# A change to a kernel

A Trainium2 kernel in raw Bass. Each change is traced through the code before it is run; then its result is given, and at the end why.

## The inputs

From the reference program:

~~~python
D_MODEL = 1024
BATCH = 1
SEQ = 512
DEPTH = 1
CHUNK = 64
N_META = 16
LEAD_PAD = 112
QBLOCK = 128
MIX_WIDTH = D_MODEL
RET_HEADS = 4
RET_DIM = MIX_WIDTH // 2 // RET_HEADS
DSA_HEADS = 8
DSA_OUT_DIM = MIX_WIDTH // 2 // DSA_HEADS
DSA_KV_DIM = 128
DSA_QK_DIM = DSA_KV_DIM
IDX_HEADS = 8
IDX_DIM = 64
DSA_TOPK_MAX = 256
ROPE_THETA = 10000.0
PEER_HEADS = 8
PEER_NKEYS = 128
PEER_N_EXPERTS = PEER_NKEYS * PEER_NKEYS
PEER_KEY_DIM = 256
PEER_TOPK = 16
PEER_BLOCK = 128
EPS = 1e-6
NEG = -1e30
SPLIT_SIZES = (RET_HEADS * RET_DIM,) * 4 + (DSA_HEADS * DSA_QK_DIM, DSA_KV_DIM, DSA_KV_DIM,
                                            IDX_HEADS * IDX_DIM, IDX_DIM, IDX_HEADS)
IN_WIDTH = sum(SPLIT_SIZES)
kernel_name = "hybrid_retention_dsa_peer_meta"
_drawn_inputs = setup_inputs
def setup_inputs(seed: int = 0) -> dict:
    key = jax.random.key(seed)
    ks = jax.random.split(key, 12)
    f32 = jnp.float32
    x = jax.random.normal(ks[0], (BATCH, SEQ, D_MODEL), f32)
    meta_tokens = jax.random.normal(ks[1], (N_META, D_MODEL), f32)
    norm_mix = 1.0 + 0.02 * jax.random.normal(ks[2], (DEPTH, D_MODEL), f32)
    w_in = jax.random.normal(ks[3], (DEPTH, D_MODEL, IN_WIDTH), f32) * D_MODEL ** -0.5
    w_uv = jax.random.normal(ks[4], (DEPTH, DSA_HEADS, DSA_KV_DIM, DSA_OUT_DIM), f32) * DSA_KV_DIM ** -0.5
    w_out = jax.random.normal(ks[5], (DEPTH, MIX_WIDTH, D_MODEL), f32) * MIX_WIDTH ** -0.5
    norm_ffn = 1.0 + 0.02 * jax.random.normal(ks[6], (DEPTH, D_MODEL), f32)
    peer_wq = jax.random.normal(ks[7], (DEPTH, D_MODEL, PEER_HEADS, PEER_KEY_DIM), f32) * D_MODEL ** -0.5
    peer_subkeys = jax.random.normal(ks[8], (DEPTH, PEER_HEADS, 2, PEER_NKEYS, PEER_KEY_DIM // 2), f32) * (PEER_KEY_DIM // 2) ** -0.5
    peer_u = jax.random.normal(ks[9], (DEPTH, PEER_N_EXPERTS, D_MODEL), f32) * D_MODEL ** -0.5
    peer_v = jax.random.normal(ks[10], (DEPTH, PEER_N_EXPERTS, D_MODEL), f32) * PEER_HEADS ** -0.5
    norm_final = 1.0 + 0.02 * jax.random.normal(ks[11], (D_MODEL,), f32)
    return {"x": x, "meta_tokens": meta_tokens, "norm_mix": norm_mix, "w_in": w_in,
            "w_uv": w_uv, "w_out": w_out, "norm_ffn": norm_ffn, "peer_wq": peer_wq,
            "peer_subkeys": peer_subkeys, "peer_u": peer_u, "peer_v": peer_v,
            "norm_final": norm_final}
def setup_inputs(seed=0):
    import zlib
    import numpy as np
    out = dict(_drawn_inputs(seed))
    spreads = {}
    factors = {}
    for name, (base, spread) in spreads.items():
        noise = np.random.default_rng([zlib.crc32(name.encode()), seed]).standard_normal(out[name].shape)
        drawn = base * np.exp(spread * noise) if base else spread * noise
        out[name] = __import__('jax').numpy.asarray(drawn.astype(out[name].dtype))
    for name, factor in factors.items():
        out[name] = (out[name] * factor).astype(out[name].dtype)
    return out
~~~

## The kernel

This version passes the check below. Parts that the changes do not touch are left out, as marked.

~~~python
from contextlib import ExitStack
import numpy as np
import concourse.bass as bass
from concourse import mybir
P = 128
D = 1024
KT = D // P
META = 16
FRAMES = 512
NB = FRAMES // P
ROWS = META + FRAMES
CHUNK = 64
RET_HEADS, RET_DIM = 4, 128
DSA_HEADS, DSA_DIM, DSA_OUT = 8, 128, 64
IDX_HEADS, IDX_DIM = 8, 64
TOPK = min(256, FRAMES // 4)
# ... lines 17 to 21 left out
MIX = RET_HEADS * RET_DIM
# ... lines 23 to 52 left out
WQ_RING = 3
ZERO_STORES = P // ZERO_ROWS
def tables():
    f = np.float32
    pos = np.concatenate([np.arange(META, ROWS), np.arange(META)]).astype(f)
    out = {}
    for name, d in (("rope128", RET_DIM), ("rope64", IDX_DIM)):
# ... lines 60 to 65 left out
        t[:META, NB] = full[FRAMES:]
        out[name] = t
    gamma = 1.0 - 2.0 ** (-5.0 - np.arange(RET_HEADS))
    m = np.arange(P)[:, None]
    n = np.arange(FRAMES)[None, :]
    seen = (m // CHUNK) <= (n // CHUNK)
    decay = np.zeros((P, RET_HEADS, FRAMES), f)
    decay_meta = np.zeros((META, RET_HEADS, FRAMES), f)
    for h in range(RET_HEADS):
        decay[:, h] = np.where(seen, gamma[h] ** np.abs(n - m), 0.0) * RET_DIM ** -0.5
        decay_meta[:, h] = gamma[h] ** (n + META - np.arange(META)[:, None]) * RET_DIM ** -0.5
    out["decay"] = decay
    out["decay_meta"] = decay_meta
    out["ident"] = np.eye(P, dtype=f)
    out["iota"] = np.tile(np.arange(P, dtype=f), (P, 1))
    return out
def program(nc, io):
    with ExitStack() as ctx:
        in_phase, lasting = [], []
        def sem(name):
            in_phase.append(nc.alloc_semaphore(name))
            return in_phase[-1]
# ... lines 88 to 94 left out
        def sb(name, shape, dt=F32, c=None, side=None):
            return (c or ctx).enter_context(nc.sbuf_tensor(name, shape, dt, side=side))
        def sb_high(name, shape, dt=F32, c=None):
            return sb(name, shape, dt, c, "right")
        ident = sb("ident", [P, P])
        iota = sb("iota", [P, P])
        psum = ctx.enter_context(nc.psum_tensor("psum", [P, 8, 512], F32))
# ... lines 102 to 105 left out
        base = dict(nc=nc, io=io, sem=sem, sb=sb, psum=psum, ident=ident, iota=iota, gates_d=gates_d, acts_d=acts_d, acts_s=acts_s)
        with ExitStack() as rows_ctx:
# ... lines 108 to 110 left out
            high = ExitStack()
            stream = ExitStack()
            ret = dict(
                rq_t=sb_high("rq_t", [P, RET_HEADS, FRAMES], c=high),
                rk_t=sb_high("rk_t", [P, RET_HEADS, ROWS], c=high),
                rv=sb_high("rv", [P, NB + 1, 512], c=high),
            )
            st = dict(
                dq_t=sb("dq_t", [P, DSA_HEADS, FRAMES], c=stream),
                dk_t=sb("dk_t", [P, ROWS], c=stream),
                dv=sb("dv", [P, NB + 1, DSA_DIM], c=stream),
                bias=sb("sel_bias", [P, NB, ROWS], c=stream),
                gate=sb("gate", [P, NB, 512], c=stream),
            )
            st.update(rq_t=ret["rq_t"], rk_t=ret["rk_t"], rv=ret["rv"])
            with ExitStack() as c2:
                hi = sb("h_hi", [P, KT, ROWS], F32R, c=c2)
                lo = sb("h_lo", [P, KT, ROWS], F32R, c=c2)
                ws = WeightStream(c2, "in", sem, sb)
                with ExitStack() as c3:
                    normed_inputs(c3, hi, lo, mixed, st, ws, **base)
                with ExitStack() as c3:
                    project(c3, hi, lo, st, mixed, ws, **base)
            free_semaphores()
            ret["decay"] = sb_high("decay", [P, RET_HEADS, FRAMES], c=high)
            ret["decay_m"] = sb_high("decay_m", [META, RET_HEADS, FRAMES], c=high)
            ret["ret_scores"] = sb_high("ret_scores", [P, 2, NB + 1, FRAMES], c=high)
            heads = NB * DSA_HEADS
            ab = dict(
                sums=sb("ret_sums", [P, RET_HEADS, FRAMES], c=stream),
                stats=sb("ret_stats", [P, RET_HEADS, NB, 6], c=stream),
                moments=sb("ret_moments", [P, RET_HEADS, NB, 2], c=stream),
                rstd=sb("ret_rstd", [P, RET_HEADS, NB], c=stream),
                var=sb("ret_var", [P, RET_HEADS, NB], c=stream),
                ret_step=sb("ret_step", [P, RET_HEADS, NB], c=stream),
                masked=sb("att_masked", [P, 3, ROWS], c=stream),
                probs=sb("att_probs", [P, 3, ROWS], c=stream),
                probs_t=sb("att_probs_t", [P, 2, NB, P], c=stream),
                meta_probs=sb("att_meta_probs", [P, 2, P], c=stream),
                meta_t=sb("att_meta_t", [P, P], c=stream),
# ... lines 151 to 157 stand in the diff
                shift=sb("att_shift", [P, heads], c=stream),
                total=sb("att_total", [P, heads], c=stream),
                inv=sb("att_inv", [P, heads], c=stream),
                g_row=sb("g_ffn_row", [P, D], c=stream),
                mean=sb("ffn_mean", [P, NB], c=stream),
                rstd_f=sb("ffn_rstd", [P, NB], c=stream),
                step=sb("ffn_step", [P, NB], c=stream),
            )
            ss = sb("ss_ffn", [P, NB, 2], c=stream)
            high.close()
            high = ExitStack()
            x_hi = sb_high("x_hi", [P, KT, FRAMES], F32R, c=high)
            x_lo = sb_high("x_lo", [P, KT, FRAMES], F32R, c=high)
            ws_out = WeightStream(stream, "out", sem, sb)
            stream.close()
            h2 = mixed
            with ExitStack() as c:
                ut = UpTiles(high, "u", lasting_sem, sb_high, psum, (6, 7))
# ... lines 176 to 180 left out
                with ExitStack() as c3:
                    wq = TileStream(c3, "wq", lasting_sem, sb, psum, (0, 1), WQ_RING, WQ_RING)
                    mix_rows(ab, st, ret, mixed, x_hi, x_lo, ws_out, ss, wq, ut, g_row_d=g_row_d, **base)
                    with ExitStack() as c4:
                        route(c4, x_hi, x_lo, places, expert, gates, zeroed, wq, ut, **base)
                high.close()
                g_final = sb_high("g_final", [P, D], c=c)
                g_final_in = lasting_sem("g_final_in")
                with ExitStack() as c2:
                    dn = DownTiles(c2, sb, sb_high)
                    experts(c2, x_hi, x_lo, h2, places, expert, gates, zeroed, ut, dn, ss_final, rstd_final, g_final, g_final_in, **base)
            nc.clear_and_free_semaphores(in_phase + lasting)
def normed_inputs(c, hi, lo, mixed, st, ws, **base):
    nc, io, sem, sb, psum = (base[x] for x in ("nc", "io", "sem", "sb", "psum"))
    ident, iota = base["ident"], base["iota"]
    spare = st["gate"][0:META].rearrange("p b n -> p (b n)")
    xm, xmn = spare[:, 0:D], spare[:, D:2 * D]
    pads = (st["rv"][:, 0], st["dv"][:, 0])
    xn = sb("xn_mix", [P, NB, D], c=c)
    gcol = sb("gcol_mix", [P, KT], c=c)
    mt = sb("mt_mix", [P, KT, META], c=c)
# ... lines 202 to 208 left out
    meta_in = sem("meta_rows_in")
# ... lines 210 to 221 left out
    GROUPS = (slice(0, 3), slice(3, NB + 1))
    EARLY_TURNS, LATE_TURNS = 20, 4
    with nc.Block() as block:
        @block.sync
        def _(sp):
            sp.dma_start(ident[:], io["ident"]).then_inc(ident_in, 16)
            sp.dma_start(xm, io["meta_tokens"]).then_inc(meta_in, 16)
# ... lines 229 to 245 left out
        def _(dve):
# ... lines 247 to 256 left out
            nc.vector.tensor_scalar(xmn, xm, rstd[0:META, 0:1], None, ALU.mult).then_inc(scaled, 1)
# ... lines 258 to 261 left out
            nc.vector.tensor_tensor(mt[:], psum[:, META_BANK, 0:KT * META].rearrange("p (k m) -> p k m", m=META),
                                    gcol[:].unsqueeze(2).broadcast_to([P, KT, META]), ALU.mult).then_inc(mt_done, 1)
            dve.wait_ge(mt_done, 1)
            nc.vector.tensor_copy(hi[:, :, 0:META], mt[:]).then_inc(mt_done, 1)
            dve.wait_ge(mt_done, 2)
            nc.vector.tensor_tensor(lo[:, :, 0:META], mt[:], hi[:, :, 0:META].bitcast(F32), ALU.subtract).then_inc(mt_done, 1)
# ... lines 268 to 270 left out
            for k in range(KT):
                dve.wait_ge(hi_done, k + 1)
                nc.vector.scalar_tensor_tensor(
                    out=lo[:, k, META:ROWS], in0=psum[:, k, :], scalar=gcol[:, k:k + 1],
                    in1=hi[:, k, META:ROWS].bitcast(F32), op0=ALU.mult, op1=ALU.subtract).then_inc(lo_done, 1)
        @block.scalar
        def _(act):
# ... lines 278 to 285 left out
            load_root_table(nc, sb, c, "mix", ident)
            act.wait_ge(ss_init, 1)
            act.wait_ge(meta_in, 16)
            nc.scalar.activation(xmn, xm, ACT.Square, accum_out=ss[0:META, 0:1]).then_inc(squared, 1)
# ... lines 290 to 341 left out
    def __init__(self, c, name, sem, sb, ring=WRING):
        self.ring = ring
        self.raw = sb("raw_" + name, [P, RAWRING, 512], c=c)
# ... lines 345 to 350 left out
def load_unit(sp, ws, u, pieces):
# ... lines 352 to 354 left out
    for src in pieces:
        w = src.shape[1]
        sp.dma_start(ws.raw[:, u % RAWRING, at:at + w], src).then_inc(ws.loaded[u % RAWRING], 16)
        at += w
def split_hi(nc, act, ws, u, loads, w):
# ... lines 360 to 362 left out
    nc.scalar.activation(ws.hi[:, u % ws.ring, 0:w], ws.raw[:, u % RAWRING, 0:w], ACT.Copy).then_inc(ws.hi_done, 1)
# ... lines 364 to 385 left out
def project(c, hi, lo, st, mixed, ws, nc, io, sem, sb, psum, ident, **_):
# ... lines 387 to 454 left out
    with nc.Block() as block:
        @block.sync
        def _(sp):
            sp.dma_start(rope128[:], io["rope128"]).then_inc(tables_in, 16)
            sp.dma_start(rope64[:], io["rope64"]).then_inc(tables_in, 16)
            for u in range(KT, len(units)):
                load_unit(sp, ws, u, in_unit(io, u))
                if u == len(units) // 2:
                    sp.dma_start(mixed[:, NB - 1, 0:FRAMES], io["decay"][:, 0]).then_inc(first_decay_in, 16)
                    sp.dma_start(mixed[0:META, NB - 1, FRAMES:2 * FRAMES], io["decay_meta"][:, 0]).then_inc(first_decay_in, 16)
# ... lines 465 to 517 left out
        def dve_rotate(dve, i):
# ... lines 519 to 524 left out
            for src, heads, w, table, dst in rope_parts(name, b):
# ... lines 526 to 534 left out
                else:
                    cos = table[0:r, b, 0].unsqueeze(1).unsqueeze(1).broadcast_to([r, heads, 2, half])
                    nc.vector.tensor_tensor(tc, x, cos, ALU.mult)
                    for t in range(2):
                        sin = table[0:r, b, 1 + t].unsqueeze(1).broadcast_to([r, heads, half])
# ... lines 540 to 612 left out
        def _(act):
            def copy_turned(i):
# ... lines 615 to 619 left out
                col = META + b * P if b < NB else 0
                if name == "misc":
                    nc.scalar.activation(st["dk_t"][:, col:col + r], bank[:, 0:r], ACT.Copy)
                    nc.scalar.activation(ik_t[:, col:col + r], bank[:, P:P + r], ACT.Copy).then_inc(turned_copied, 1)
                    return
                v = bank.rearrange("p (h n) -> p h n", n=P)[:, :, 0:r]
                if name == "rk":
                    dst = st["rk_t"][:, :, col:col + r]
                else:
                    tile, h0 = {"iq": (iq_t, 0), "dq0": (st["dq_t"], 0), "dq1": (st["dq_t"], 4), "rq": (st["rq_t"], 0)}[name]
                    dst = tile[:, h0:h0 + 4, b * P:(b + 1) * P]
                nc.scalar.activation(dst, v, ACT.Copy).then_inc(turned_copied, 1)
            def copy_plain(i):
# ... lines 633 to 636 left out
                if name == "rg":
                    nc.scalar.activation(st["gate"][:, b], bank, ACT.Silu).then_inc(copied, 1)
                elif name == "rv":
                    nc.scalar.activation(st["rv"][0:r, slot], bank[0:r], ACT.Copy).then_inc(copied, 1)
                else:
                    act.wait_ge(cos_done, nrot[i] + 1)
                    if b < NB:
                        nc.scalar.activation(iw[:, b], bank[:, 256 + IDX_DIM:MISC_W], ACT.Copy,
                                             scale=float(IDX_HEADS ** -0.5 * IDX_DIM ** -0.5))
                    nc.scalar.activation(st["dv"][0:r, slot], bank[0:r, P:2 * P], ACT.Copy).then_inc(copied, 1)
# ... lines 647 to 669 left out
def refine_rstd(nc, dve, refined, n, rstd, var, step):
# ... lines 671 to 675 left out
    nc.vector.tensor_tensor(step, step, var, ALU.mult).then_inc(refined, 1)
    dve.wait_ge(refined, at + 3)
    nc.vector.tensor_scalar(step, step, -0.5, 1.5, ALU.mult, ALU.add).then_inc(refined, 1)
    dve.wait_ge(refined, at + 4)
    nc.vector.tensor_tensor(rstd, rstd, step, ALU.mult).then_inc(refined, 1)
    dve.wait_ge(refined, at + 5)
def mix_rows(ab, st, ret, mixed, x_hi, x_lo, ws, ss, wq, ut, nc, io, sem, sb, psum, ident, g_row_d, **_):
# ... lines 683 to 689 stand in the diff
    mean, rstd_f = ab["mean"], ab["rstd_f"]
    raw_rows = ws.raw[:].rearrange("p r n -> p (r n)").rearrange("p (r d) -> p r d", d=D)
    xn = [raw_rows[:, 0], raw_rows[:, 1]] + [x[:].rearrange("p r n -> p (r n)")[:, 0:D] for x in (masked, probs)]
    tables_in = [sem(f"decay_in{h}") for h in range(RET_HEADS)]
    meta_in = sem("decay_meta_in")
# ... lines 695 to 700 left out
    summed = sem("ret_summed")
# ... lines 702 to 706 left out
    sums_copied = sem("ret_sums_copied")
    normed = sem("ret_normed")
    gated = sem("ret_gated")
    att_scored = sem("att_scored")
    mask_done = sem("att_mask_done")
    shift_done = sem("att_shift_done")
# ... lines 713 to 720 stand in the diff
    meta_gathered = sem("meta_probs_gathered")
    meta_turned = sem("meta_probs_turned")
# ... lines 723 to 730 stand in the diff
    m_hi_done = sem("m_hi_done")
    m_lo_done = sem("m_lo_done")
    projected = sem("out_projected")
    x_in = [sem(f"x_res_in{b}") for b in range(NB)]
# ... lines 735 to 743 left out
    ORDER = list(range(NB))[::-1]
    LAST = NB - 1
    UNITS = NB * DSA_HEADS
    STEPS = UNITS + 4
# ... lines 748 to 753 stand in the diff
    HEAD_GROUPS = (slice(0, RET_HEADS - 1), slice(RET_HEADS - 1, RET_HEADS))
    LATE_ROOT = DSA_HEADS
    LAST_HEAD, LAST_SUMS = RET_HEADS - 1, 7
    def queries(j):
        return 0 if j == 0 else (j - 1) * P
    def keys(j):
        return slice(0, META) if j == 0 else slice(META + (j - 1) * P, META + j * P)
    def sums_bank(h):
        return h if h < LAST_HEAD else LAST_SUMS
    def block_of(i):
        return ORDER[i // DSA_HEADS]
# ... lines 765 to 770 left out
    def cols(p):
        return slice(ORDER[p] * P, (ORDER[p] + 1) * P)
    def filler(i):
        if i == UNITS + 1:
            return LAST, 0
        p, s = divmod(i - (DSA_HEADS + 3), DSA_HEADS)
        return (p, s) if 0 <= p < LAST else (None, None)
    with nc.Block() as block:
        @block.sync
        def _(sp):
            def load_w(u):
                half, k = divmod(SLOT_OF.index(u), KT)
                load_unit(sp, ws, u, [io["w_out"][k * P:(k + 1) * P, half * 512:half * 512 + 512]])
            def load_rows(p):
                b = ORDER[p]
                sp.wait_ge(m_turned, 2 * p + 2)
                sp.dma_start(mixed[:, b], io["x"][b * P:(b + 1) * P, :]).then_inc(x_in[b], 16)
            sp.dma_start(decay_m[:], io["decay_meta"]).then_inc(meta_in, 16)
            for h in range(1, RET_HEADS):
                sp.dma_start(decay[:, h], io["decay"][:, h]).then_inc(tables_in[h], 16)
            sp.dma_start(w_uv[:], io["w_uv"]).then_inc(uv_in, 16)
            with nc.allow_non_contiguous_dma("one row of gains"):
                sp.dma_start(g_row_d.rearrange("o (k p) -> p (o k)", p=P), io["norm_ffn"]).then_inc(g_turned, 16)
            for u in range(RAWRING):
                load_w(u)
            sp.wait_ge(g_turned, 16)
            sp.dma_start(g_row[:], g_row_d[0:1, :].broadcast_to([P, D])).then_inc(g_in, 16)
# ... lines 798 to 802 left out
            for t in range(2):
                wq.load(sp, io["peer_wq"], t)
            load_rows(LAST)
            for t in range(2, 4):
                wq.load(sp, io["peer_wq"], t)
# ... lines 808 to 811 left out
        def _(pool):
            nc.gpsimd.memset(ret_scores[:, :, 0, :], 0.0).then_inc(padded, 1)
            for i in range(UNITS):
                p, h = divmod(i, DSA_HEADS)
# ... lines 816 to 818 left out
                nc.gpsimd.tensor_copy(meta_probs[:, p % 2, h * META:(h + 1) * META],
                                      probs[:, i % 3, 0:META]).then_inc(meta_gathered, 1)
        @block.tensor
        def _(pe):
            def ret_score(h):
                for j in range(NB + 1):
# ... lines 825 to 827 left out
                    m, q0 = (META if j == 0 else P), queries(j)
                    nc.tensor.matmul(psum[0:m, 4 + i % 4, 0:FRAMES - q0], rk_t[:, h, keys(j)],
                                     rq_t[:, h, q0:FRAMES], start=True, stop=True).then_inc(scored, 1)
            def weigh(h, blocks):
                pe.wait_ge(decayed, (h + 1) * (NB + 1))
                for b in blocks:
                    for j in range(b + 2):
                        at = b * P - queries(j)
                        last = nc.tensor.matmul(psum[:, sums_bank(h), b * P:(b + 1) * P], ret_scores[:, h % 2, j, at:at + P],
                                                rv[:, j, h * RET_DIM:(h + 1) * RET_DIM],
                                                start=(j == 0), stop=(j == b + 1))
                if b == NB - 1:
                    last.then_inc(summed, 1)
            def scores(i):
                b, h = block_of(i), i % DSA_HEADS
# ... lines 843 to 845 left out
                else:
                    pe.wait_ge(sums_copied, i + 2)
                for x in range(n):
                    last = nc.tensor.matmul(psum[:, 2 * (i % 2) + x, 0:w], st["dq_t"][:, h, b * P:(b + 1) * P],
                                            st["dk_t"][:, x * w:(x + 1) * w], start=True, stop=True)
                last.then_inc(att_scored, 1)
            def turn_probs(i):
                b = block_of(i)
# ... lines 854 to 876 stand in the diff
                pe.wait_ge(meta_gathered, (p + 1) * DSA_HEADS)
                if p:
                    pe.wait_ge(m_lo_done, 2 * p)
                else:
                    pe.wait_ge(meta_w_done, 1)
# ... lines 882 to 898 stand in the diff
                    pe.wait_ge(m_lo_done, n)
                if r:
                    pe.wait_ge(att_done, p + 1)
                else:
                    pe.wait_ge(gated, RET_HEADS)
                if r == 0:
                    pe.wait_ge(meta_copied, p + 1)
                for x in range(HALF):
                    k = r * HALF + x
                    last = nc.tensor.transpose(psum[:, T_BANK, x * P:(x + 1) * P], mixed[:, b, k * P:(k + 1) * P], ident[:])
# ... lines 909 to 921 left out
            def turn_normed(p):
                pe.wait_ge(scaled, p + 1)
                for r in range(2):
# ... lines 925 to 927 left out
                    for x in range(HALF):
                        k = r * HALF + x
                        last = nc.tensor.transpose(psum[:, NORM_BANKS[n % 5], x * P:(x + 1) * P],
                                                   xn[p][:, k * P:(k + 1) * P], ident[:])
                    last.then_inc(n_turned, 1)
            def first_query(j, ks):
                if ks.start == 0:
                    pe.wait_ge(wq.lo_done, j + 1)
                    pe.wait_ge(added, 2 * LAST + j)
                for k in ks:
                    three_pass(nc, wq.bank[j][:, P:FRAMES], wq.hi[:, j, k], wq.lo[:, j, k],
                               x_hi[:, k, P:FRAMES], x_lo[:, k, P:FRAMES], k == 0, k == KT - 1)
            def rest_of_query(j):
                pe.wait_ge(n_lo_done, 2 * NB)
                for k in range(KT):
                    last = three_pass(nc, wq.bank[j][:, 0:P], wq.hi[:, j, k], wq.lo[:, j, k],
                                      x_hi[:, k, 0:P], x_lo[:, k, 0:P], k == 0, k == KT - 1)
                last.then_inc(wq.product_done, 1)
            ret_score(0)
            for h in range(RET_HEADS):
                if h + 1 < RET_HEADS:
                    ret_score(h + 1)
                if h + 1 == LAST_HEAD:
                    scores(0)
                if h < LAST_HEAD:
# ... lines 953 to 968 stand in the diff
                    weigh_dv_meta()
                if 3 <= i < UNITS + 3:
                    values(i - 3)
                if 2 <= i < UNITS + 2:
# ... lines 973 to 1001 left out
        def _(dve):
            def decays(h):
                table, table_m = mixed[:, LAST, 0:FRAMES], mixed[0:META, LAST, FRAMES:2 * FRAMES]
                if h:
                    dve.wait_ge(tables_in[h], 16)
                    dve.wait_ge(meta_in, 16)
                    table, table_m = decay[:, h], decay_m[:, h]
                for j in range(NB + 1):
                    i = h * (NB + 1) + j
                    dve.wait_ge(scored, i + 1)
                    if h >= 2:
                        dve.wait_ge(summed, h - 1)
                    m, w = (META if j == 0 else P), FRAMES - queries(j)
                    nc.vector.tensor_tensor(ret_scores[0:m, h % 2, j, 0:w], psum[0:m, 4 + i % 4, 0:w],
                                            (table if j else table_m)[:, 0:w], ALU.mult).then_inc(decayed, 1)
            def statistics(h):
                dve.wait_ge(sums_copied, h + 1)
# ... lines 1019 to 1027 left out
            def inverse_roots(g):
                hs = HEAD_GROUPS[g]
                dve.wait_ge(root, g + 1)
                refine_rstd(nc, dve, refined, g, rstd[:, hs], var[:, hs], ab["ret_step"][:, hs])
            def normalize(h):
                hcols = slice(h * P, (h + 1) * P)
# ... lines 1034 to 1036 left out
            def gate_head(h):
                hcols = slice(h * P, (h + 1) * P)
                dve.wait_ge(normed, (h + 1) * NB)
                nc.vector.tensor_tensor(mixed[:, :, hcols], mixed[:, :, hcols], st["gate"][:, :, hcols],
                                        ALU.mult).then_inc(gated, 1)
            def mask(i):
# ... lines 1043 to 1047 left out
                nc.vector.tensor_tensor_reduce(out=split(masked[:, i % 3, 0:w], b), in0=in_bank(i),
                                               in1=split(st["bias"][:, b, 0:w], b), scale=1.0, scalar=TAKEN,
# ... lines 1050 to 1052 left out
            def copy_probs(i):
                b = block_of(i)
                dve.wait_ge(probs_turned, i + 1)
                if i >= 2:
                    dve.wait_ge(valued, i - 1)
                nc.vector.tensor_copy(probs_t[:, i % 2, 0:b + 1, :],
                                      psum[:, 4, 0:(b + 1) * P].rearrange("p (j n) -> p j n", n=P)).then_inc(probs_copied, 1)
# ... lines 1060 to 1068 stand in the diff
                nc.vector.tensor_tensor(meta_w[:], psum[:, T_BANK, :].rearrange("p (h d) -> p h d", d=DSA_OUT),
                                        own_head[:].unsqueeze(2).broadcast_to([P, DSA_HEADS, DSA_OUT]),
                                        ALU.mult).then_inc(meta_w_done, 1)
            def finish(p):
                hs = slice(p * DSA_HEADS, (p + 1) * DSA_HEADS)
                dve.wait_ge(exp_done, (p + 1) * DSA_HEADS)
                nc.vector.reciprocal(inv[:, hs], total[:, hs]).then_inc(inv_done, 1)
# ... lines 1076 to 1082 stand in the diff
                dve.wait_ge(m_hi_done, 2 * p + r + 1)
                ks = slice(r * HALF, (r + 1) * HALF)
                nc.vector.tensor_tensor(x_lo[:, ks, cols(p)], psum[:, T_BANK, :].rearrange("p (k n) -> p k n", n=P),
                                        x_hi[:, ks, cols(p)].bitcast(F32), ALU.subtract).then_inc(m_lo_done, 1)
            def add_rows(p, half):
                b, dcols = ORDER[p], slice(half * 512, half * 512 + 512)
# ... lines 1089 to 1092 left out
            def reciprocal_roots(g):
                ps = slice(LAST, NB) if g else slice(0, LAST)
# ... lines 1095 to 1098 left out
            def refine(g):
                ps = slice(LAST, NB) if g else slice(0, LAST)
                dve.wait_ge(ffn_root, g + 1)
                refine_rstd(nc, dve, refined, 2 + g, rstd_f[:, ps], mean[:, ps], ab["step"][:, ps])
# ... lines 1103 to 1107 left out
            def low_normed(p, r):
                dve.wait_ge(n_hi_done, 2 * p + r + 1)
                ks = slice(r * HALF, (r + 1) * HALF)
# ... lines 1111 to 1116 left out
            for h in range(RET_HEADS - 2):
# ... lines 1118 to 1120 left out
                for u in range(2 * h, 2 * h + 2):
                    split_lo(nc.vector, dve, ws, u, 512)
                statistics(h)
            statistics(LAST_HEAD - 1)
# ... lines 1125 to 1130 stand in the diff
                p, s = filler(i - 1)
                if s == 0:
                    low_mixed(p, 0)
                if s == 2:
# ... lines 1135 to 1142 left out
                if i >= DSA_HEADS + 3 and (i - 3) % DSA_HEADS == 0:
                    finish((i - 3) // DSA_HEADS - 1)
                if 2 <= i < UNITS + 2:
# ... lines 1146 to 1168 left out
            wq.split_lo(nc.vector, dve, 0)
# ... lines 1170 to 1173 left out
            wq.split_lo(nc.vector, dve, 1)
# ... lines 1175 to 1178 left out
            wq.split_lo(nc.vector, dve, 2)
            for r in range(2):
                low_normed(LAST, r)
            wq.split_lo(nc.vector, dve, 3)
        @block.scalar
        def _(act):
            def high_mixed(p, r):
                act.wait_ge(m_turned, 2 * p + r + 1)
                nc.scalar.activation(x_hi[:, r * HALF:(r + 1) * HALF, cols(p)],
                                     psum[:, T_BANK, :].rearrange("p (k n) -> p k n", n=P), ACT.Copy).then_inc(m_hi_done, 1)
# ... lines 1189 to 1192 left out
            def ffn_sqrt(g):
                ps = slice(LAST, NB) if g else slice(0, LAST)
                act.wait_ge(mean_done, g + 1)
                nc.scalar.activation(rstd_f[:, ps], mean[:, ps], ACT.Sqrt).then_inc(ffn_root, 1)
            def high_normed(p, r):
                act.wait_ge(n_turned, 2 * p + r + 1)
                nc.scalar.activation(x_hi[:, r * HALF:(r + 1) * HALF, cols(p)],
                                     psum[:, NORM_BANKS[(2 * p + r) % 5], :].rearrange("p (k n) -> p k n", n=P),
                                     ACT.Copy).then_inc(n_hi_done, 1)
            def copy_sums(h):
                act.wait_ge(summed, h + 1)
                nc.scalar.activation(sums[:, h], psum[:, sums_bank(h), :], ACT.Copy).then_inc(sums_copied, 1)
# ... lines 1205 to 1208 left out
            def exponentials(i):
# ... lines 1210 to 1214 left out
                nc.scalar.activation(probs[:, i % 3, 0:w], masked[:, i % 3, 0:w], ACT.Exp, bias=shift[:, i:i + 1],
                                     scale=scale, accum_out=total[:, i:i + 1]).then_inc(exp_done, 1)
            nc.scalar.activation(ab["unused"][:], ident[:, 0:1], ACT.Exp)
# ... lines 1218 to 1225 left out
            nc.scalar.activation(ab["unused"][:], ident[:, 0:1], ACT.Exp)
            for i in range(STEPS):
                if 0 < i < UNITS:
# ... lines 1229 to 1232 left out
                    ret_sqrt(1)
                if i >= DSA_HEADS + 1 and (i - 1) % DSA_HEADS == 0:
                    p = (i - 1) // DSA_HEADS - 1
                    act.wait_ge(meta_turned, p + 1)
# ... lines 1237 to 1247 stand in the diff
                p, s = filler(i)
                if s == 0:
                    high_mixed(p, 0)
                if s == 2:
                    high_mixed(p, 1)
                if UNITS <= i < UNITS + LAST:
                    for half in range(2):
                        square(i - UNITS, half)
            ffn_sqrt(0)
            high_mixed(LAST, 1)
            wq.split_hi(nc, act, 0)
            wq.split_hi(nc, act, 1)
# ... lines 1260 to 1265 left out
            wq.split_hi(nc, act, 2)
            for r in range(2):
                high_normed(LAST, r)
            wq.split_hi(nc, act, 3)
            for t in range(2):
                ut.split_hi(nc, act, t)
class TileStream:
    def __init__(self, c, name, sem, sb, psum, banks, raws, slots):
        self.raws = raws
        self.slots = slots
        self.raw = sb("ts_raw_" + name, [P, raws, KT, P], c=c)
# ... lines 1277 to 1284 left out
    def load(self, sp, tiles, n):
        if n >= self.raws:
            sp.wait_ge(self.lo_done, n - self.raws + 1)
        sp.dma_start(self.raw[:, n % self.raws], tiles[n]).then_inc(self.loaded[n % self.raws], 16)
    def split_hi(self, nc, act, n):
# ... lines 1290 to 1292 left out
        nc.scalar.activation(self.hi[:, n % self.slots], self.raw[:, n % self.raws], ACT.Copy).then_inc(self.hi_done, 1)
    def split_lo(self, eng_ops, eng, n):
        eng.wait_ge(self.hi_done, n + 1)
        eng_ops.tensor_tensor(self.lo[:, n % self.slots], self.raw[:, n % self.raws], self.hi[:, n % self.slots].bitcast(F32),
# ... lines 1297 to 1306 left out
class UpTiles(TileStream):
    RAW = 4
    OUT = 4
    def __init__(self, c, name, sem, sb, psum, banks):
        super().__init__(c, name, sem, sb, psum, banks, self.RAW, 2)
        self.out = sb("ut_out_" + name, [P, self.OUT, FRAMES], c=c)
# ... lines 1313 to 1321 left out
    def store(self, sp, acts_d, acts_s, n):
# ... lines 1323 to 1325 left out
        sp.dma_start(acts_s[n], self.out[:, i, DENSE:FRAMES]).then_inc(self.sparse_stored[i], 16)
def route(c, x_hi, x_lo, places, expert, gates, zeroed, wq, ut, nc, io, sem, sb, psum, ident, iota, gates_d, acts_d, acts_s, **_):
# ... lines 1328 to 1337 left out
    q_t = sb("q_t", [P, 2 * G, FRAMES], c=c)
# ... lines 1339 to 1385 left out
    with nc.Block() as block:
        @block.sync
        def _(sp):
# ... lines 1389 to 1393 left out
            def store_zeros(x):
                rows = slice(x * ZERO_ROWS, (x + 1) * ZERO_ROWS)
                sp.dma_start(gates_d[:, rows], zeros[:].unsqueeze(1).broadcast_to([P, ZERO_ROWS, DENSE])).then_inc(zeroed, 16)
# ... lines 1397 to 1414 left out
        def _(pe):
# ... lines 1416 to 1419 left out
            def scores(n):
# ... lines 1421 to 1423 left out
                if b == 0:
                    pe.wait_ge(wq.bank_read, (g + 1) * G)
# ... lines 1426 to 1430 left out
            def up(t):
                ut.product(nc, pe, x_hi, x_lo, t, t % 2, t < 2)
# ... lines 1433 to 1448 left out
        def _(act):
            def split_q(j):
                wq.split_hi(nc, act, j)
            def copy_q(j):
                g, x = divmod(j, G)
                act.wait_ge(wq.product_done, j + 1)
# ... lines 1455 to 1457 left out
                nc.scalar.activation(q_t[:, g % 2 * G + x], bank, ACT.Copy).then_inc(wq.bank_read, 1)
            def copy_scores(n):
# ... lines 1460 to 1462 left out
                nc.scalar.activation(s[:, n % 2].rearrange("p g m -> p (g m)"), psum[:, 2 + n % 4, :],
                                     ACT.Copy).then_inc(s_copied, 1)
# ... lines 1465 to 1666 left out
def experts(c, x_hi, x_lo, acc, places, expert, gates, zeroed, ut, dn, ss, rstd, g_final, g_final_in, nc, io, sem, sb, psum, ident, iota, gates_d,
# ... lines 1668 to 1712 left out
    with nc.Block() as block:
# ... lines 1714 to 1839 left out
        def _(act):
# ... lines 1841 to 1845 left out
            def split_down(e):
# ... lines 1847 to 1850 left out
                nc.scalar.activation(dn.v_hi[:, i], dn.v_raw[:, e % RAW], ACT.Copy).then_inc(v_hi_done, 1)
                act.wait_ge(coef_done, e + 1)
                nc.scalar.activation(dn.c_hi[:, i], dn.coef[:, e % 2], ACT.Copy).then_inc(c_hi_done, 1)
# ... lines 1854 to 1871 left out
        def _(sp):
# ... lines 1873 to 1900 left out
            sp.dma_start(g_final[:], io["norm_final"][0:1, :].broadcast_to([P, D])).then_inc(g_final_in, 16)
# ... lines 1902 to 1979 left out
    io = {k: nc.dram_tensor("in_" + k, v.shape, F32, kind="ExternalInput").ap() for k, v in arrays.items()}
# ... lines 1981 to 1984 left out
~~~

## The check

Each version is built for the chip and then run in the instruction-level simulator with its race detector on. The run must end, and the outputs must be finite and agree with the reference within bounds. A version can fail by a data race, a semaphore race, a deadlock, NaN or inf, wrong values, a read of memory that it has not written, or a refusal by the build. The simulator fills memory that was never written with NaN and refuses most reads of bytes that still belong to an earlier tile.

## Change 1, to the kernel above

~~~diff
--- before.py
+++ after.py
@@ -151,7 +151,6 @@
                 meta_w=sb("att_meta_w", [P, DSA_HEADS, DSA_OUT], c=stream),
                 dv_meta_t=sb("att_dv_meta_t", [P, DSA_HEADS, META], c=stream),
                 own_head=sb("att_own_head", [P, DSA_HEADS], c=stream),
-                out_t=sb("att_out_t", [P, 2, P], c=stream),
                 w_uv=sb("w_uv", [P, DSA_HEADS, DSA_OUT], c=stream),
                 unused=sb("unused_exp", [P, 1], c=stream),
                 peak=sb("att_peak", [P, heads], c=stream),
@@ -683,7 +682,7 @@
     decay, decay_m, ret_scores = ret["decay"], ret["decay_m"], ret["ret_scores"]
     rq_t, rk_t, rv = ret["rq_t"], ret["rk_t"], ret["rv"]
     sums, stats, moments, rstd, var = ab["sums"], ab["stats"], ab["moments"], ab["rstd"], ab["var"]
-    masked, probs, probs_t, out_t, w_uv = ab["masked"], ab["probs"], ab["probs_t"], ab["out_t"], ab["w_uv"]
+    masked, probs, probs_t, w_uv = ab["masked"], ab["probs"], ab["probs_t"], ab["w_uv"]
     peak, shift, total, inv, g_row = ab["peak"], ab["shift"], ab["total"], ab["inv"], ab["g_row"]
     meta_probs, meta_t, meta_w, dv_meta_t, own_head = (
         ab[x] for x in ("meta_probs", "meta_t", "meta_w", "dv_meta_t", "own_head"))
@@ -713,8 +712,6 @@
     exp_done = sem("att_exp_done")
     probs_turned = sem("att_probs_turned")
     probs_copied = sem("att_probs_copied")
-    dv_meta_turned = sem("dv_meta_turned")
-    dv_meta_copied = sem("dv_meta_copied")
     own_head_done = sem("own_head_done")
     meta_product = sem("meta_w_product")
     meta_w_done = sem("meta_w_done")
@@ -723,8 +720,10 @@
     meta_copied = sem("meta_probs_copied")
     meta_added = sem("meta_added")
     valued = sem("att_valued")
-    out_copied = sem("att_out_copied")
-    upped = sem("att_upped")
+    dv_turned = sem("dv_turned")
+    dv_copied = sem("dv_copied")
+    dv_product = sem("dv_up_product")
+    dv_up_copied = sem("dv_up_copied")
     inv_done = sem("att_inv_done")
     att_done = sem("att_done")
     m_turned = sem("m_turned")
@@ -748,6 +747,9 @@
     scale = float(DSA_DIM ** -0.5)
     HALF = KT // 2
     T_BANK, NORM_BANKS = 5, (2, 4, 6, 7, 5)
+    META_T_BANK, ATT_BANKS, UP_BANKS = 6, (7, 6), (4, 5)
+    dv_up = wq.raw[:, 0:2].rearrange("p r k e -> p (r k e)").rearrange("p (j n) -> p j n", j=NB)
+    dv_t = wq.raw[:, 2].rearrange("p k e -> p (k e)")[:, 0:FRAMES]
     seen = loads_by_unit([1] * (2 * KT))
     SLOT_OF = [0, 1, 2, 3, 8, 9, 10, 11, 4, 5, 6, 7, 12, 13, 14, 15]
     EARLY_W = 7
@@ -854,23 +856,41 @@
                 pe.wait_ge(exp_done, i + 1)
                 if i:
                     pe.wait_ge(probs_copied, i)
+                else:
+                    pe.wait_ge(dv_up_copied, NB - 1)
                 for j in range(b + 1):
                     last = nc.tensor.transpose(psum[:, 4, j * P:(j + 1) * P],
                                                probs[:, i % 3, META + j * P:META + (j + 1) * P], ident[:])
                 last.then_inc(probs_turned, 1)
             def values(i):
                 b = block_of(i)
+                p, h = divmod(i, DSA_HEADS)
                 pe.wait_ge(probs_copied, i + 1)
-                if i:
-                    pe.wait_ge(out_copied, i)
+                if i == 0:
+                    pe.wait_ge(sums_copied, RET_HEADS)
+                    pe.wait_ge(dv_up_copied, NB)
+                if h == 0 and p >= 2:
+                    pe.wait_ge(att_done, p - 1)
+                ocols = slice(h * DSA_OUT, (h + 1) * DSA_OUT)
                 for j in range(b + 1):
-                    last = nc.tensor.matmul(psum[:, 6, 0:P], st["dv"][:, j + 1], probs_t[:, i % 2, j, :],
-                                            start=(j == 0), stop=(j == b))
+                    last = nc.tensor.matmul(psum[:, ATT_BANKS[p % 2], ocols], probs_t[:, i % 2, j, :], dv_up[:, j, ocols],
+                                            start=(h == 0 and j == 0), stop=False)
                 last.then_inc(valued, 1)
+            def turn_dv():
+                for j in range(NB):
+                    last = nc.tensor.transpose(psum[:, T_BANK, j * P:(j + 1) * P], st["dv"][:, j + 1], ident[:])
+                last.then_inc(dv_turned, 1)
+            def up_dv(j):
+                pe.wait_ge(dv_copied, 1)
+                if j >= 2:
+                    pe.wait_ge(dv_up_copied, j - 1)
+                nc.tensor.matmul(psum[:, UP_BANKS[j % 2], :], dv_t[:, j * P:(j + 1) * P],
+                                 w_uv[:].rearrange("p h d -> p (h d)"), start=True, stop=True).then_inc(dv_product, 1)
             def turn_dv_meta():
-                nc.tensor.transpose(psum[:, T_BANK, 0:META], st["dv"][0:META, 0], ident[0:META, 0:META]).then_inc(dv_meta_turned, 1)
+                nc.tensor.transpose(psum[:, META_T_BANK, 0:META], st["dv"][0:META, 0], ident[0:META, 0:META]).then_inc(dv_turned, 1)
             def weigh_dv_meta():
-                pe.wait_ge(dv_meta_copied, 1)
+                pe.wait_ge(dv_copied, 2)
+                pe.wait_ge(dv_up_copied, NB)
                 nc.tensor.matmul(psum[:, T_BANK, :], dv_meta_t[:].rearrange("p h k -> p (h k)"),
                                  w_uv[:].rearrange("p h d -> p (h d)"), start=True, stop=True).then_inc(meta_product, 1)
             def turn_meta(p):
@@ -882,17 +902,8 @@
                 nc.tensor.transpose(psum[:, T_BANK, 0:P], meta_probs[:, p % 2], ident[:]).then_inc(meta_turned, 1)
             def add_meta(p):
                 pe.wait_ge(meta_copied, p + 1)
-                nc.tensor.matmul(psum[:, 7, :], meta_t[:], meta_w[:].rearrange("p h d -> p (h d)"),
+                nc.tensor.matmul(psum[:, ATT_BANKS[p % 2], :], meta_t[:], meta_w[:].rearrange("p h d -> p (h d)"),
                                  start=False, stop=True).then_inc(meta_added, 1)
-            def up(i):
-                p, h = divmod(i, DSA_HEADS)
-                pe.wait_ge(out_copied, i + 1)
-                if h == 0 and p:
-                    pe.wait_ge(att_done, p)
-                if i == 0:
-                    pe.wait_ge(sums_copied, RET_HEADS)
-                nc.tensor.matmul(psum[:, 7, h * DSA_OUT:(h + 1) * DSA_OUT], out_t[:, i % 2], w_uv[:, h],
-                                 start=(h == 0), stop=False).then_inc(upped, 1)
             def turn_mixed(p, r):
                 b, n = ORDER[p], 2 * p + r
                 if n:
@@ -953,16 +964,18 @@
                     weigh(h, range(NB))
             weigh(LAST_HEAD, range(NB - 1))
             scores(1)
+            turn_dv()
+            turn_dv_meta()
             weigh(LAST_HEAD, range(NB - 1, NB))
             pe.wait_ge(uv_in, 16)
-            turn_dv_meta()
             for i in range(STEPS):
+                if i < 2:
+                    up_dv(2 * i)
+                    up_dv(2 * i + 1)
                 if 1 < i < UNITS:
                     scores(i)
                 if i >= DSA_HEADS + 1 and (i - 1) % DSA_HEADS == 0:
                     turn_meta((i - 1) // DSA_HEADS - 1)
-                if i >= 4:
-                    up(i - 4)
                 if i >= DSA_HEADS + 3 and (i - 3) % DSA_HEADS == 0:
                     add_meta((i - 3) // DSA_HEADS - 1)
                 if i == 3:
@@ -1060,9 +1073,9 @@
             def copy_dv_meta():
                 nc.vector.tensor_reduce(own_head[:], ident[:].rearrange("p (h k) -> p h k", k=META),
                                         AX.X, ALU.add).then_inc(own_head_done, 1)
-                dve.wait_ge(dv_meta_turned, 1)
-                nc.vector.tensor_copy(dv_meta_t[:], psum[:, T_BANK, 0:META].unsqueeze(1).broadcast_to([P, DSA_HEADS, META])
-                                      ).then_inc(dv_meta_copied, 1)
+                dve.wait_ge(dv_turned, 2)
+                nc.vector.tensor_copy(dv_meta_t[:], psum[:, META_T_BANK, 0:META].unsqueeze(1).broadcast_to([P, DSA_HEADS, META])
+                                      ).then_inc(dv_copied, 1)
             def own_heads():
                 dve.wait_ge(own_head_done, 1)
                 dve.wait_ge(meta_product, 1)
@@ -1076,7 +1089,7 @@
                 dve.wait_ge(inv_done, p + 1)
                 dve.wait_ge(meta_added, p + 1)
                 nc.vector.tensor_tensor(mixed[:, ORDER[p], MIX:D].rearrange("p (h d) -> p h d", d=DSA_OUT),
-                                        psum[:, 7, :].rearrange("p (h d) -> p h d", d=DSA_OUT),
+                                        psum[:, ATT_BANKS[p % 2], :].rearrange("p (h d) -> p h d", d=DSA_OUT),
                                         inv[:, hs].unsqueeze(2).broadcast_to([P, DSA_HEADS, DSA_OUT]),
                                         ALU.mult).then_inc(att_done, 1)
             def low_mixed(p, r):
@@ -1125,6 +1138,8 @@
             variance(0)
             for u in range(4, EARLY_W):
                 split_lo(nc.vector, dve, ws, u, 512)
+            dve.wait_ge(dv_turned, 1)
+            nc.vector.tensor_copy(dv_t, psum[:, T_BANK, :]).then_inc(dv_copied, 1)
             for i in range(STEPS):
                 if 0 < i < UNITS:
                     mask(i)
@@ -1237,11 +1252,10 @@
                     if p:
                         act.wait_ge(meta_added, p)
                     nc.scalar.activation(meta_t[:], psum[:, T_BANK, 0:P], ACT.Copy).then_inc(meta_copied, 1)
-                if 3 <= i < UNITS + 3:
-                    act.wait_ge(valued, i - 2)
-                    if i >= 5:
-                        act.wait_ge(upped, i - 4)
-                    nc.scalar.activation(out_t[:, (i - 3) % 2], psum[:, 6, 0:P], ACT.Copy).then_inc(out_copied, 1)
+                if i < 2:
+                    for j in (2 * i, 2 * i + 1):
+                        act.wait_ge(dv_product, j + 1)
+                        nc.scalar.activation(dv_up[:, j], psum[:, UP_BANKS[j % 2], :], ACT.Copy).then_inc(dv_up_copied, 1)
                 for u in range(2 * i - 11, 2 * i - 9):
                     if EARLY_W <= u < 2 * KT:
                         split_hi(nc, act, ws, u, seen[u], 512)
~~~

### Trace

1. Hunks in order.
- `out_t` leaves `ab` (1,024 bytes per partition) and its unpacking.
- `dv_meta_turned`, `dv_meta_copied`, `out_copied` and `upped` go. `dv_turned`, `dv_copied`, `dv_product` and `dv_up_copied` come.
- `META_T_BANK` = 6, `ATT_BANKS` = (7, 6), `UP_BANKS` = (4, 5). `dv_up` is a view of `wq.raw[:, 0:2]`, and `dv_t` is a view of `wq.raw[:, 2]`.
- `turn_probs`, `values`, `turn_dv`, `up_dv`, `turn_dv_meta` and `weigh_dv_meta` change: banks 4 to 7, and PE reads of `dv_up`, `dv_t`, `w_uv` and `probs_t`.
- `up` goes, and `add_meta` writes `ATT_BANKS[p % 2]`.
- PE program: `turn_dv` and `turn_dv_meta` come before the last `weigh`, and `up_dv` runs at steps 0 and 1.
- DVE: the `dv_t` copy is added, the meta copy reads bank 6, and the finishing product reads the alternating bank.
- ACT: four copies into `dv_up` replace the `out_t` copies.

2. Shapes. `wq.raw` is `[P, 3, 8, 128]`, 4,096 bytes per slot. Slots 0 and 1 give 2,048 floats, so `dv_up` is `[P, 4, 512]`. Slot 2 gives 1,024 floats, of which `dv_t` takes 512. In `values`, `probs_t[:, i % 2, j, :]` is key by query and `dv_up[:, j, ocols]` is key by 64 outputs, so the product is query by 64. This equals the old `dv` then `w_uv` pair. `up_dv` contracts over the 128 value dims. The shapes are right.

3. Banks 5 and 6 at `turn_dv` and `turn_dv_meta`. Could retention scores still be read there? `weigh(LAST_HEAD, range(NB - 1))` has waited for `decayed` 20, so DVE has read every score bank. `up_dv(1)` writes bank 5 after `pe.wait_ge(dv_copied, 1)`, so the `dv_t` copy has finished. Closed.

4. Banks 4 and 5 afterwards. `up_dv(2)` waits `dv_up_copied` 1 and `up_dv(3)` waits 2. `turn_probs(0)` reuses bank 4 after `dv_up_copied` 3, which covers j = 0 and j = 2. `weigh_dv_meta` reuses bank 5 after 4. Each matches the copy it needs.

5. Banks 7 and 6 as accumulators. `values(0)` waits `sums_copied` 4 before bank 7. `values(8)` opens bank 6: its earlier reader is the meta copy, and `turn_meta(0)` at step 9 waited `meta_w_done`, which follows that copy on DVE through `meta_product`. `values(16)` waits `att_done` 1 and `values(24)` waits 2, which are the right finishes. Only h = 0, j = 0 has `start`. The Trainium skill's PSUM page says that this clears the bits of the bank for the quadrants written, so later heads overwrite their own columns first and then add. `add_meta(0)` at step 11 precedes `values(8)` and uses the other bank. Closed.

6. Counts and cycles. `dv_turned` is raised only by PE, in the order `turn_dv`, `turn_dv_meta`. `dv_copied` is raised only by DVE: 1 before the loop, 2 in `copy_dv_meta`, whose call stands in lines left out. ACT at step 0 waits `dv_product` 1 and 2, and PE issues both at its step 0 once `uv_in` and `dv_copied` 1 are there. No cycle shows in the printed lines. The old `out_copied` and `upped` waits go along with every use of `out_t`. `probs_t` slots remain guarded by `valued`.

7. Who owns the bytes of `wq.raw`? `stream.close()` runs before `wq = TileStream(c3, "wq", ...)`, both on the left side, so `wq` is laid into the region given back by `stream`. From the bottom that region holds `dq_t` (8 × 512 × 4 = 16,384 bytes), `dk_t` (2,112), `dv` (2,560), `bias` (8,448) and `gate` (8,192), 37,696 in all. `raw` is the first tensor of `TileStream` and takes 12,288. Only lines 176 to 180 can place something beneath it, and their sizes are not printed. Names passed on are `places`, `expert` and `gates`. At 128 selections per token over 4 blocks, each would be about 2,048 bytes, giving a base near 6 KiB. Then `raw` spans roughly 6 to 18 KiB, on top of `dq_t` heads 3 to 7 and part of `dk_t`.

8. Are those tiles dead at steps 0 and 1? No. `scores(i)` reads `st["dq_t"][:, h, ...]` and `st["dk_t"]` for every i up to 31, while DVE writes `dv_t` before the loop and ACT writes `dv_up` at steps 0 and 1. Any base below 29,504 bytes puts the start of `raw` on `dq_t`, `dk_t`, `dv` or `bias`, all of which are still needed. A higher base puts it on `gate` and the first `ab` tiles such as `sums`, also live then. Only a large placement hidden in the left-out lines avoids this. The overwritten queries would give wrong scores, and a score read against these writes is not ordered by any printed wait aimed at it.

9. The other end: when is `wq.raw` refilled? SP runs `for t in range(2): wq.load(sp, io["peer_wq"], t)`. `load` waits only if `n >= self.raws`, and for n = 0 and 1 with 3 raws it does not. Before it stand lines 798 to 802, left out, which presumably hold the remaining `load_w` calls and `load_rows(p)` for p = 0 to 2. `load_rows(2)` waits `m_turned` 6, which PE reaches around step 29.

10. Who still reads slot 0 then? For p = 3, b = 0, so `values(24)` to `values(31)` read `dv_up[:, 0, ocols]`, the first 2,048 bytes of slot 0. They are issued at steps 27 to 34. If nothing but `m_turned` 6 released it, a load of slot 0 could land while `values(27)` to `values(31)` read it. The diff adds no SP wait on `valued`. A hidden wait on `att_scored` 32 would free `dq_t` but not this, since `scores(31)` is at step 31 and `values(31)` at step 34. Only a hidden wait on late values, or on something after them, would order it. Slot 1 (`dv_up[:, 2:4]`) is last read for p = 1 and is clear by then. Slot 2 loads after `load_rows(LAST)`, long after `dv_t` is used.

11. Late banks. `NORM_BANKS` takes bank 6 for n = 2, and bank 6 now holds block p = 3 until `att_done` 4. Turning the mixed rows of p = 3 from r = 1 waits `att_done` 4 on the same PE queue. The place of `turn_normed` is left out, but its inputs wait on statistics for the added rows. No fault is shown.

12. Weighing. PSUM banks, shapes and counts hold. The borrowed `wq.raw` is the weak place twice. Its bytes come from the closed `stream` region that `dq_t` and its neighbours still occupy, and unless a left-out wait orders it, SP can refill slot 0 while block 0's values read it. Both rest partly on left-out lines. The forecast is a data race on these bytes, with wrong values as the next most likely face of the same fault.

Verdict before the run: it fails with a data race (chance of passing: 36 in 100).

### Result

The version read memory that it had not written, or went out of bounds.

~~~text
RuntimeError: Attempt to read data for sbuf tensor dq_t (id: 14) accessed memory that's potentially conflicting with
  - ts_raw_wq (line 96, 
~~~

## Trying a fix

Steps 7 and 8 found it: the message's `dq_t` is read where `ts_raw_wq`, the tensor behind `wq.raw`, holds bytes; the text is cut there. `decay_m`, widened in its reserved 8,192 bytes, and unused `decay[:, 0]` replace the borrow, which also removes step 10's refill.

~~~diff
--- before.py
+++ after.py
@@ -134,5 +134,5 @@
             free_semaphores()
             ret["decay"] = sb_high("decay", [P, RET_HEADS, FRAMES], c=high)
-            ret["decay_m"] = sb_high("decay_m", [META, RET_HEADS, FRAMES], c=high)
+            ret["decay_m"] = sb_high("decay_m", [P, RET_HEADS, FRAMES], c=high)
             ret["ret_scores"] = sb_high("ret_scores", [P, 2, NB + 1, FRAMES], c=high)
             heads = NB * DSA_HEADS
@@ -749,6 +749,5 @@
     T_BANK, NORM_BANKS = 5, (2, 4, 6, 7, 5)
     META_T_BANK, ATT_BANKS, UP_BANKS = 6, (7, 6), (4, 5)
-    dv_up = wq.raw[:, 0:2].rearrange("p r k e -> p (r k e)").rearrange("p (j n) -> p j n", j=NB)
-    dv_t = wq.raw[:, 2].rearrange("p k e -> p (k e)")[:, 0:FRAMES]
+    dv_up, dv_t = decay_m, decay[:, 0]
     seen = loads_by_unit([1] * (2 * KT))
     SLOT_OF = [0, 1, 2, 3, 8, 9, 10, 11, 4, 5, 6, 7, 12, 13, 14, 15]
@@ -788,5 +787,5 @@
                 sp.wait_ge(m_turned, 2 * p + 2)
                 sp.dma_start(mixed[:, b], io["x"][b * P:(b + 1) * P, :]).then_inc(x_in[b], 16)
-            sp.dma_start(decay_m[:], io["decay_meta"]).then_inc(meta_in, 16)
+            sp.dma_start(decay_m[0:META], io["decay_meta"]).then_inc(meta_in, 16)
             for h in range(1, RET_HEADS):
                 sp.dma_start(decay[:, h], io["decay"][:, h]).then_inc(tables_in[h], 16)
@@ -1019,5 +1018,5 @@
                     dve.wait_ge(tables_in[h], 16)
                     dve.wait_ge(meta_in, 16)
-                    table, table_m = decay[:, h], decay_m[:, h]
+                    table, table_m = decay[:, h], decay_m[0:META, h]
                 for j in range(NB + 1):
                     i = h * (NB + 1) + j
~~~

The last `decayed` count precedes `dv_turned`, `dv_product` and the copies into `dv_up`, so the tables are dead by then. `x_lo` ends 256 bytes above `decay[:, 0]`, and the allocation total stays. `ut.raw` overlaps both tiles; its loads likely follow `load_rows(LAST)` and its `m_turned` 8. The other risk is `ws_out` reaching `decay_m`, since its ring size is left out. The sizes around it suggest a gap, so a pass is likelier than not. Chance of passing: 79 in 100.

The patched version passed the check.

The run confirms that `dv_up` and `dv_t` can stand in the decay tiles; the patched version was not run on a chip. The patch cures the fault, adds no wait and keeps the whole change. The place of the `ut` loads and the reach of `ws_out` were guesses at left-out lines. The pass fits them but shows neither directly, and no hunk was tested alone.

## Why change 1 failed

The message shows the deciding rule: most reads through one tile of bytes that another tile holds are refused. Here the read goes through `dq_t`, and `ts_raw_wq` holds the bytes. `scores(0)` and `scores(1)` precede `turn_dv()`, so the refused read is likely one from `scores(2)` on.

Before the change, no printed line wrote `wq.raw` before the `wq.load` calls late on SP, so the queries kept their bytes. On a chip (not run) the queries in the shared bytes that are written before their scores would be lost, since the code places both tiles on the same SBUF bytes.

The trace in hindsight. Steps 7 and 8 reached the cause, but step 8 named its form wrongly: "not ordered by any printed wait aimed at it". PE's own waits order much of it. `up_dv` waits `dv_copied` 1, and `up_dv(3)` waits `dv_up_copied` 2, both before `scores(2)`. `turn_probs(0)` waits 3 before `scores(3)`, and `values(0)` waits 4 before `scores(4)`. So `scores(2)` follows the `dv_t` copy and the first two `dv_up` copies, `scores(3)` also the third, and every score from `scores(4)` on follows all of them.

No printed wait orders `scores(2)` after the last two `dv_up` copies, or `scores(3)` after the last. The run reported no race, so the forecast of a data race in step 12 and in the verdict was wrong.

Step 8 also calls `dv` "still needed". For the writes into `dv_up` that is false: they follow its last printed reads, in `turn_dv` and `turn_dv_meta`. Only the `dv_t` copy, which waits `dv_turned` 1, is not ordered after `turn_dv_meta`. `dq_t`, `dk_t` and `bias` are still read. Step 7's base near 6 KiB was a guess about sizes that are not printed; the bound of 29,504 bytes in step 8 did not depend on it.

Step 10's second hazard, SP refilling slot 0 under late `values`, was not shown by the failing run. The patched version cannot have it, because `dv_up` left `wq.raw`.

To carry over. When a change borrows a tile allocated after a `close()` for early scratch, list every tile of the closed region still read after the first borrowed write. Then check whether existing waits order those reads after it: if so, expect for most of them a refused read of another tile's bytes and not a race. Where some reads are unordered, the refusal can still be what the run reports.
